# A change to a kernel

A Trainium2 kernel in Tile. Each change is traced through the code before it is run; then its result is given, and at the end why.

## The inputs

From the reference program:

~~~python
D_MODEL = 1024
BATCH = 1
SEQ = 256
DEPTH = 2
EPS = 1e-6
NEG_BIG = -1e30
CONV_A_WIDTH = D_MODEL
CONV_A_K = 3
ATTN_HEADS = 16
HEAD_DIM = 64
ATTN_WIDTH = ATTN_HEADS * HEAD_DIM
ROT_DIM = HEAD_DIM // 4
ROPE_THETA = 500000.0
DILATED_PATTERNS = ((128, 1), (512, 4), (2048, 16))
Q_BLOCK = 128
SSD_EXPAND = 2
SSD_WIDTH = SSD_EXPAND * D_MODEL
SSD_HEAD_DIM = 64
SSD_HEADS = SSD_WIDTH // SSD_HEAD_DIM
SSD_GROUPS = 4
SSD_STATE = 128
SSD_CONV_K = 5
SSD_CHUNK = 128
SSD_CONV_DIM = SSD_WIDTH + 2 * SSD_GROUPS * SSD_STATE
N_BRANCH = 3
D_FF = 4 * D_MODEL
IN_SIZES = (3 * CONV_A_WIDTH, 3 * ATTN_WIDTH, SSD_WIDTH, SSD_CONV_DIM, 2 * SSD_HEADS, N_BRANCH * D_MODEL)
D_IN_PROJ = 3 * CONV_A_WIDTH + 3 * ATTN_WIDTH + SSD_WIDTH + SSD_CONV_DIM + 2 * SSD_HEADS + N_BRANCH * D_MODEL
kernel_name = "hybrid_conv_dilattn_ssd_encoder"
_drawn_inputs = setup_inputs
def setup_inputs(seed: int = 0) -> dict:
    key = jax.random.key(seed)
    ks = jax.random.split(key, 20)
    f32 = jnp.float32
    nrm = lambda k, shape, scale: jax.random.normal(k, shape, f32) * scale
    x = jax.random.normal(ks[0], (BATCH, SEQ, D_MODEL), f32)
    offsets = jax.random.randint(ks[1], (BATCH, 1), 0, 1024, dtype=jnp.int32)
    positions = offsets + jnp.arange(SEQ, dtype=jnp.int32)[None, :]
    dt_init = jnp.exp(jax.random.uniform(ks[9], (DEPTH, 2, SSD_HEADS), f32, math.log(1e-3), math.log(1e-1)))
    return {
        "x": x,
        "positions": positions,
        "mix_norm_w": 1.0 + nrm(ks[2], (DEPTH, D_MODEL), 0.02),
        "w_in": nrm(ks[3], (DEPTH, D_MODEL, D_IN_PROJ), D_MODEL ** -0.5),
        "conv_a_w": nrm(ks[4], (DEPTH, CONV_A_K, CONV_A_WIDTH), CONV_A_K ** -0.5),
        "w_a_out": nrm(ks[5], (DEPTH, CONV_A_WIDTH, D_MODEL), CONV_A_WIDTH ** -0.5),
        "w_b_out": nrm(ks[6], (DEPTH, ATTN_WIDTH, D_MODEL), ATTN_WIDTH ** -0.5),
        "ssd_conv_w": nrm(ks[7], (DEPTH, SSD_CONV_K, SSD_CONV_DIM), SSD_CONV_K ** -0.5),
        "ssd_conv_b": nrm(ks[8], (DEPTH, SSD_CONV_DIM), 0.02),
        "ssd_a_log": jnp.log(jax.random.uniform(ks[10], (DEPTH, 2, SSD_HEADS), f32, 1.0, 16.0)),
        "ssd_dt_bias": dt_init + jnp.log(-jnp.expm1(-dt_init)),
        "ssd_d": 1.0 + nrm(ks[11], (DEPTH, SSD_HEADS), 0.02),
        "ssd_norm_w": 1.0 + nrm(ks[12], (DEPTH, SSD_WIDTH), 0.02),
        "w_c_out": nrm(ks[13], (DEPTH, SSD_WIDTH, D_MODEL), SSD_WIDTH ** -0.5),
        "w_o": nrm(ks[14], (DEPTH, D_MODEL, D_MODEL), D_MODEL ** -0.5),
        "mlp_norm_w": 1.0 + nrm(ks[15], (DEPTH, D_MODEL), 0.02),
        "w_ff1": nrm(ks[16], (DEPTH, D_MODEL, D_FF), D_MODEL ** -0.5),
        "w_ff2": nrm(ks[17], (DEPTH, D_FF, D_MODEL), D_FF ** -0.5),
        "final_norm_w": 1.0 + nrm(ks[18], (D_MODEL,), 0.02),
    }
def setup_inputs(seed=0):
    import zlib
    import numpy as np
    out = dict(_drawn_inputs(seed))
    spreads = {}
    factors = {'ssd_conv_b': 3.032, 'ssd_d': 8.0, 'ssd_norm_w': 4.662, 'final_norm_w': 2.91}
    for name, (base, spread) in spreads.items():
        noise = np.random.default_rng([zlib.crc32(name.encode()), seed]).standard_normal(out[name].shape)
        drawn = base * np.exp(spread * noise) if base else spread * noise
        out[name] = __import__('jax').numpy.asarray(drawn.astype(out[name].dtype))
    for name, factor in factors.items():
        out[name] = (out[name] * factor).astype(out[name].dtype)
    return out
~~~

## The kernel

This version passes the check below.

~~~python
import math
from contextlib import ExitStack
import numpy as np
import concourse.bass as bass
import concourse.tile as tile
from concourse import mybir
from concourse._compat import with_exitstack
F32 = mybir.dt.float32
F32R = mybir.dt.float32r
I32 = mybir.dt.int32
AF = mybir.ActivationFunctionType
ALU = mybir.AluOpType
PSUM = bass.MemoryType.PSUM
P = 128
D = 1024
S = 256
DEPTH = 2
KT = 8
HEADS = 16
FF = 4 * D
EPS = 1e-6
C_MIXW, C_MLPW, C_CONVA, C_SCW, C_SCB, C_SNW, C_SD, C_DTB, C_ALOG, C_SGN = (
    0, 8, 16, 40, 160, 184, 200, 216, 217, 218)
NSMALL = 219
K_ID, K_CNT, K_TRI, K_MSK, K_SEL, K_INVF, K_ROT, K_ROTC, K_RSGN = (
    0, 128, 640, 1152, 1408, 1472, 1473, 1474, 1475)
NCONST = 1476
SWAP = [j + 8 if j < 8 else j - 8 if j < 16 else j for j in range(32)]
TWO_PI = 2.0 * math.pi
PRIO_W = 300
def _bits(v, n):
    m, e = math.frexp(v)
    return math.ldexp(round(m * 2.0**n), e - n)
PI_1 = _bits(TWO_PI, 11)
PI_2 = _bits(TWO_PI - PI_1, 11)
PI_3 = TWO_PI - PI_1 - PI_2
@with_exitstack
def trunk_kernel(ctx: ExitStack, tc: tile.TileContext, xT, pos, wst, wdt, small, fin, consts, out):
    nc = tc.nc
    PE, ACT, DVE, POOL = nc.tensor, nc.scalar, nc.vector, nc.gpsimd
    cpool = ctx.enter_context(tc.tile_pool(name="cpool", bufs=1))
    b8 = ctx.enter_context(tc.tile_pool(name="b8", bufs=10))
    wraw = ctx.enter_context(tc.tile_pool(name="wraw", bufs=5))
    wspl = ctx.enter_context(tc.tile_pool(name="wspl", bufs=3))
    tmp = ctx.enter_context(tc.tile_pool(name="tmp", bufs=1))
    psp = ctx.enter_context(tc.tile_pool(name="psp", bufs=1, space=PSUM))
    x = cpool.tile([P, KT, S], F32, name="x")
    cst = cpool.tile([P, NCONST], F32, name="cst")
    sm = [cpool.tile([P, NSMALL], F32, name=f"sm{l}") for l in range(DEPTH)]
    finw = cpool.tile([P, KT], F32, name="finw")
    posi = cpool.tile([P, S], I32, name="posi")
    nc.scalar.dma_start(sm[0], small[0])
    nc.scalar.dma_start(cst, consts)
    nc.gpsimd.dma_start(posi, pos.to_broadcast([P, S]))
    nc.gpsimd.dma_start(sm[1], small[1])
    nc.gpsimd.dma_start(finw, fin)
    ident = cst[:, K_ID : K_ID + 128]
    cntm = cst[:, K_CNT : K_CNT + 512].rearrange("p (q k) -> p q k", q=2)
    tri = cst[:, K_TRI : K_TRI + 512].rearrange("p (j l) -> p j l", j=4)
    mskL = cst[:, K_MSK : K_MSK + 128]
    mskU = cst[:, K_MSK + 128 : K_MSK + 256]
    ones = cpool.tile([P, 2], F32, name="ones")
    nc.gpsimd.memset(ones, 1.0)
    epsc = cpool.tile([P, 1], F32, name="epsc")
    nc.gpsimd.memset(epsc, EPS)
    sel = cpool.tile([P, 64], F32R, name="sel")
    ACT.copy(sel, cst[:, K_SEL : K_SEL + 64])
    cosT = cpool.tile([P, S], F32, name="cosT")
    sinT = cpool.tile([P, S], F32, name="sinT")
    def bank(tag, bufs):
        return psp.tile([P, 512], F32, name=tag, tag=tag, bufs=bufs)
    class Stream:
        def __init__(self, n_pairs, src):
            self.src, self.n = src, 2 * n_pairs
            self.i = 0
        def _split(self, rawap):
            wh = wspl.tile([P, 1024], F32R, name="wh")
            wl = wspl.tile([P, 1024], F32R, name="wl")
            ACT.copy(wh, rawap)
            DVE.tensor_tensor(wl, rawap, wh.bitcast(F32), ALU.subtract)
            return wh, wl
        def next(self):
            with tc.high_priority(offset=PRIO_W):
                return self._next()
        def _next(self):
            raw = wraw.tile([P, 1024], F32, name="raw")
            nc.sync.dma_start(raw, self.src[self.i // 2][:, (self.i % 2) * 1024 : (self.i % 2) * 1024 + 1024])
            self.i += 1
            return self._split(raw)
    def split_to(dst_h, dst_l, src):
        ACT.copy(dst_h, src)
        DVE.tensor_tensor(dst_l, src, dst_h.bitcast(F32), ALU.subtract)
    def mm3(ps, w, r, kts, first, last):
        wh, wl = (t.rearrange("p (k c) -> p k c", k=8) for t in w)
        rh, rl = r
        n = len(kts)
        for i, kt in enumerate(kts):
            PE.matmul(ps, wh[:, i, :], rh[:, kt, :], start=first and i == 0, stop=False)
            PE.matmul(ps, wh[:, i, :], rl[:, kt, :], start=False, stop=False)
            PE.matmul(ps, wl[:, i, :], rh[:, kt, :], start=False, stop=last and i == n - 1)
    K8 = list(range(8))
    def chunk(st, ps, half, r):
        mm3(ps[:, half * 256 : half * 256 + 256], st.next(), r, K8, True, True)
    class Squares:
        def __init__(self):
            self.acc = None
        def add(self, c):
            sq = tmp.tile([P, 512], F32, name="sq", tag="t2", bufs=5)
            ACT.activation(sq, c, AF.Square)
            if self.acc is None:
                self.acc = tmp.tile([P, 512], F32, name="sqa", bufs=2)
                self.first = sq
                self.n = 1
            elif self.n == 1:
                DVE.tensor_tensor(self.acc, self.first, sq, ALU.add)
                self.n = 2
            else:
                DVE.tensor_tensor(self.acc, self.acc, sq, ALU.add)
        def mean(self, n, sqrt):
            ps = bank("pt", 1)
            for t in range(2):
                for h in range(2):
                    PE.matmul(ps[:, t : t + 1], self.acc[:, h * 256 + t * 128 : h * 256 + t * 128 + 128],
                              ones[:, 0:1], start=h == 0, stop=h == 1)
            ms = tmp.tile([P, 2], F32, name="ms", bufs=2)
            rs = tmp.tile([P, 2], F32, name="rs", bufs=2)
            if sqrt:
                ACT.activation(ms, ps[:, 0:2], AF.Sqrt, bias=epsc, scale=1.0 / n)
            else:
                DVE.tensor_scalar(ms, ps[:, 0:2], 1.0 / n, EPS, ALU.mult, ALU.add)
            DVE.reciprocal(rs, ms)
            return rs
    def scaled_split(dst, kt, wcol):
        h, lo = dst
        ACT.activation(h[:, kt, :], x[:, kt, :], AF.Copy, scale=wcol)
        DVE.scalar_tensor_tensor(lo[:, kt, :], x[:, kt, :], wcol, h[:, kt, :].bitcast(F32),
                                 ALU.mult, ALU.subtract)
    def bcast_tokens(rs, ps):
        for t in range(2):
            PE.matmul(ps[:, t * 128 : t * 128 + 128], rs[:, t : t + 1].to_broadcast([P, P]), ident,
                      start=True, stop=True)
    def rotary_tables():
        pf = tmp.tile([P, S], F32, name="pf", tag="rt0")
        DVE.tensor_copy(pf, posi)
        ang = tmp.tile([P, S], F32, name="ang", tag="rt1")
        DVE.tensor_scalar(ang, pf, cst[:, K_INVF : K_INVF + 1], None, ALU.mult)
        MAG = 1.5 * 2.0**23
        k = tmp.tile([P, S], F32, name="rk", tag="rt2")
        DVE.tensor_scalar(k, ang, 1.0 / TWO_PI, MAG, ALU.mult, ALU.add)
        DVE.tensor_scalar(k, k, MAG, None, ALU.subtract)
        kh = tmp.tile([P, S], F32, name="rkh", tag="rt3")
        MAG2 = MAG * 4096.0
        DVE.tensor_scalar(kh, k, MAG2, None, ALU.add)
        DVE.tensor_scalar(kh, kh, MAG2, None, ALU.subtract)
        kl = tmp.tile([P, S], F32, name="rkl", tag="rt0")
        DVE.tensor_tensor(kl, k, kh, ALU.subtract)
        for kk, c in ((kh, PI_1), (kl, PI_1), (kh, PI_2), (kl, PI_2), (k, PI_3)):
            DVE.scalar_tensor_tensor(ang, kk, -c, ang, ALU.mult, ALU.add)
        lim = 3.1415925
        DVE.tensor_scalar(ang, ang, lim, -lim, ALU.min, ALU.max)
        sn = tmp.tile([P, S], F32, name="sn", tag="rt2")
        ACT.activation(sn, ang, AF.Sin)
        DVE.tensor_scalar(sinT, sn, cst[:, K_RSGN : K_RSGN + 1], None, ALU.mult)
        DVE.scalar_tensor_tensor(ang, ang, -1.0, ang, ALU.mult, ALU.max)
        DVE.tensor_scalar(ang, ang, -1.0, math.pi / 2, ALU.mult, ALU.add)
        cs = tmp.tile([P, S], F32, name="cs", tag="rt3")
        ACT.activation(cs, ang, AF.Sin)
        DVE.tensor_scalar(cosT, cs, cst[:, K_ROT : K_ROT + 1], cst[:, K_ROTC : K_ROTC + 1], ALU.mult, ALU.add)
    def big(name, dt=F32R):
        return b8.tile([P, 8, 256], dt, name=name, tag="b8")
    def layer(l, xw, squares):
        prm = sm[l]
        def col(c, n=1):
            return prm[:, c : c + n]
        st = Stream(108, wst[l])
        bg = []
        def pump(n):
            while n > 0 and bg:
                try:
                    next(bg[0])
                    n -= 1
                except StopIteration:
                    bg.pop(0)
        rs = squares.mean(D, True)
        pn = bank("pt", 1)
        bcast_tokens(rs, pn)
        uh, ul = u = big("uh"), big("ul")
        for kt in range(KT):
            uf = tmp.tile([P, S], F32, name="uf", tag="cacc", bufs=2)
            DVE.scalar_tensor_tensor(uf, x[:, kt, :], col(C_MIXW + kt), pn[:, 0:256], ALU.mult, ALU.mult)
            split_to(uh[:, kt, :], ul[:, kt, :], uf)
        if l == 0:
            rotary_tables()
        v = big("v", F32)
        vv = v.rearrange("p a b -> p (a b)").rearrange("p (t c) -> p t c", t=2)
        for c in range(4):
            ps = bank("mm", 3)
            wA, wB = st.next(), st.next()
            for t in range(2):
                o_ = ps[:, t * 256 : t * 256 + 256]
                for kb, (wh, wl) in enumerate((wA, wB)):
                    whv = wh.rearrange("p (k c) -> p k c", k=4)
                    wlv = wl.rearrange("p (k c) -> p k c", k=4)
                    for k in range(4):
                        kt = 4 * kb + k
                        us = slice(t * 128, t * 128 + 128)
                        PE.matmul(o_, xw[0][:, kt, us], whv[:, k, :], start=kt == 0, stop=False)
                        PE.matmul(o_, xw[0][:, kt, us], wlv[:, k, :], start=False, stop=False)
                        PE.matmul(o_, xw[1][:, kt, us], whv[:, k, :], start=False, stop=kt == 7)
            for t in range(2):
                ACT.activation(vv[:, t, c * 256 : c * 256 + 256], ps[:, t * 256 : t * 256 + 256], AF.Copy,
                               scale=rs[:, t : t + 1])
        bh = big("bh")
        bl = big("bl")
        def attention(c, qk):
            po = None
            for j in range(2):
                rows = slice(j * 64, j * 64 + 64)
                sp = bank("s", 1)
                for t in range(2):
                    PE.matmul(sp[:, t * 256 : t * 256 + 256], qk[rows, 0, t * 128 : t * 128 + 128],
                              qk[rows, 1, :], start=True, stop=True)
                sc = tmp.tile([P, 2, 256], F32, name="sc", bufs=2)
                mx = tmp.tile([P, 2], F32, name="mx", bufs=2)
                den = tmp.tile([P, 2], F32, name="den", bufs=2)
                rden = tmp.tile([P, 2], F32, name="rden", bufs=2)
                for t in range(2):
                    DVE.tensor_tensor_reduce(sc[:, t, :], sp[:, t * 256 : t * 256 + 256], cntm[:, t, :],
                                             1.0, -3.0e38, ALU.add, ALU.max, mx[:, t : t + 1])
                DVE.tensor_scalar(mx, mx, -0.125, None, ALU.mult)
                pr = sc
                for t in range(2):
                    ACT.activation(pr[:, t, :], sc[:, t, :], AF.Exp, bias=mx[:, t : t + 1], scale=0.125,
                                   accum_out=den[:, t : t + 1])
                DVE.reciprocal(rden, den)
                for t in range(2):
                    DVE.tensor_scalar(pr[:, t, :], pr[:, t, :], rden[:, t : t + 1], None, ALU.mult)
                tp_ = bank("pt", 1)
                for kb in range(2):
                    for t in range(2):
                        PE.transpose(tp_[:, kb * 256 + t * 128 : kb * 256 + t * 128 + 128],
                                     pr[:, t, kb * 128 : kb * 128 + 128], ident)
                prt = tmp.tile([P, 512], F32, name="prt", bufs=2)
                ACT.copy(prt, tp_)
                if po is None:
                    po = bank("oy", 1)
                hd = 2 * c + j
                for kb in range(2):
                    PE.matmul(po[rows, 0:256], vv[:, kb, hd * 64 : hd * 64 + 64],
                              prt[:, kb * 256 : kb * 256 + 256], start=kb == 0, stop=kb == 1)
                if j == 0:
                    yield
            ACT.copy(bh[:, c, :], po[:, 0:256])
            DVE.tensor_tensor(bl[:, c, :], po[:, 0:256], bh[:, c, :].bitcast(F32), ALU.subtract)
            yield
        for c in range(8):
            ps = bank("mm", 3)
            for h in range(2):
                chunk(st, ps, h, u)
            psv = ps.rearrange("p (h s) -> p h s", h=2)
            qk = tmp.tile([P, 2, 256], F32, name="qk", bufs=2)
            sw = tmp.tile([P, 2, 256], F32, name="sw", tag="t2", bufs=5)
            cosb = cosT.unsqueeze(1).to_broadcast([P, 2, 256])
            sinb = sinT.unsqueeze(1).to_broadcast([P, 2, 256])
            DVE.tensor_tensor(qk, psv, cosb, ALU.mult)
            DVE.stream_shuffle(sw, psv, SWAP)
            DVE.tensor_tensor(sw, sw, sinb, ALU.mult)
            DVE.tensor_tensor(qk, qk, sw, ALU.add)
            bg.append(attention(c, qk))
            pump(1)
        rdt = wraw.tile([P, 1024], F32, name="raw")
        nc.sync.dma_start(rdt, wdt[l])
        wd = st._split(rdt)
        ps = bank("mm", 3)
        mm3(ps[:, 0:256], wd, u, K8, True, True)
        dtcol = tmp.tile([P, 1], F32, name="dtcol", bufs=2)
        ACT.activation(dtcol, col(C_ALOG), AF.Exp)
        DVE.tensor_tensor(dtcol, dtcol, col(C_SGN), ALU.mult)
        r_ = tmp.tile([P, S], F32, name="dt_r", tag="rt0")
        DVE.tensor_scalar(r_, ps[:, 0:256], col(C_DTB), None, ALU.add)
        ab = tmp.tile([P, S], F32, name="dt_ab", tag="rt1")
        DVE.scalar_tensor_tensor(ab, r_, -1.0, r_, ALU.mult, ALU.max)
        ex = tmp.tile([P, S], F32, name="dt_ex", tag="rt2")
        ACT.activation(ex, ab, AF.Exp, scale=-1.0)
        DVE.tensor_scalar(ab, ex, 2.0, None, ALU.add)
        rc = tmp.tile([P, S], F32, name="dt_rc", tag="rt3")
        DVE.reciprocal(rc, ab)
        z_ = ex
        DVE.tensor_tensor(z_, ex, rc, ALU.mult)
        w_ = tmp.tile([P, S], F32, name="dt_w", tag="rt1")
        DVE.tensor_tensor(w_, z_, z_, ALU.mult)
        pl = tmp.tile([P, S], F32, name="dt_p", tag="rt3")
        DVE.tensor_scalar(pl, w_, 1.0 / 15.0, None, ALU.mult)
        for c in (13.0, 11.0, 9.0, 7.0, 5.0, 3.0):
            DVE.scalar_tensor_tensor(pl, pl, 1.0 / c, w_, ALU.add, ALU.mult)
        DVE.scalar_tensor_tensor(pl, pl, 1.0, z_, ALU.add, ALU.mult)
        DVE.tensor_scalar(r_, r_, 0.0, None, ALU.max)
        DVE.scalar_tensor_tensor(pl, pl, 2.0, r_, ALU.mult, ALU.add)
        DVE.tensor_scalar(pl, pl, dtcol, None, ALU.mult)
        tp = bank("pt", 1)
        for t in range(2):
            PE.transpose(tp[:, t * 128 : t * 128 + 128], pl[:, t * 128 : t * 128 + 128], ident)
        tpv = tp[:, 0:256].rearrange("p (t c) -> p t c", t=2)
        dtt = tmp.tile([P, 2, 128], F32, name="dtt")
        DVE.tensor_scalar(dtt[:, :, 0:64], tpv[:, :, 0:64], 1.18e-38, None, ALU.max)
        DVE.tensor_copy(dtt[:, :, 64:128], tpv[:, :, 64:128])
        lnd = tmp.tile([P, 2, 64], F32, name="lnd")
        ACT.activation(lnd, dtt[:, :, 0:64], AF.Ln)
        pc = bank("pt", 1)
        pcv = pc[:, 0:128].rearrange("p (t c) -> p t c", t=2)
        for t in range(2):
            for d in range(2):
                PE.matmul(pcv[:, t, d * 32 : d * 32 + 32], tri[:, 2 * d + t, :],
                          dtt[:, t, 64 + d * 32 : 96 + d * 32], start=True, stop=True)
        cst2 = tmp.tile([P, 2, 128], F32, name="cum2")
        bs = tmp.tile([P, 2, 64], F32, name="bs")
        DVE.tensor_tensor(bs, lnd, pcv, ALU.subtract)
        chr_ = tmp.tile([P, 2, 64], F32R, name="chr")
        ACT.copy(chr_, pcv)
        DVE.tensor_copy(cst2[:, :, 0:64], chr_.bitcast(F32))
        DVE.tensor_tensor(cst2[:, :, 64:128], pcv, chr_.bitcast(F32), ALU.subtract)
        tp2 = bank("pt", 1)
        for t in range(2):
            PE.transpose(tp2[:, t * 128 : t * 128 + 128], cst2[:, t, :], ident)
        chl = tmp.tile([P, S], F32R, name="chl")
        ACT.copy(chl, tp2[:, 0:256])
        xs = [big(f"xs{i}", F32) for i in range(2)]
        def xsr(ct):
            return xs[ct // 8][:, ct % 8, :]
        def conv5(raw, wct, dst):
            acc = tmp.tile([P, S], F32, name="cacc", bufs=2)
            wc = C_SCW + 5 * wct
            DVE.tensor_scalar(acc, raw, col(wc + 2), col(C_SCB + wct), ALU.mult, ALU.add)
            for j in (0, 1, 3, 4):
                lo, hi = max(0, 2 - j), min(S, S + 2 - j)
                DVE.scalar_tensor_tensor(acc[:, lo:hi], raw[:, lo + j - 2 : hi + j - 2], col(wc + j),
                                         acc[:, lo:hi], ALU.mult, ALU.add)
            ACT.activation(dst, acc, AF.Silu)
        yb = {}
        def ssd_group(g, bc):
            xt = tmp.tile([P, 2, 512], F32, name="xt", bufs=1)
            for t in range(2):
                tx = bank("pt", 1)
                for j in range(4):
                    PE.transpose(tx[:, j * 128 : j * 128 + 128],
                                 xsr(4 * g + j)[:, t * 128 : 128 + t * 128], ident)
                ACT.copy(xt[:, t, :], tx)
            pb = bank("fb", 2)
            for t in range(2):
                PE.matmul(pb[:, t * 256 : t * 256 + 256], bc[:, 0, t * 128 : t * 128 + 128], bc[:, 1, :],
                          start=True, stop=True)
            cb = tmp.tile([P, 512], F32, name="cb", bufs=2)
            ACT.copy(cb, pb)
            yield
            for hp in range(4):
                ct = 4 * g + hp
                py = bank("oy", 1)
                for j in range(2):
                    h = 2 * ct + j
                    fb = bank("fb", 2)
                    PE.matmul(fb[:, 0:256], sel[:, h : h + 1].to_broadcast([P, P]), chl, start=True, stop=True)
                    PE.matmul(fb[:, 256:512], sel[:, 32 + h : 33 + h].to_broadcast([P, P]), chl,
                              start=True, stop=True)
                    lg = tmp.tile([P, 512], F32, name="lg", bufs=2)
                    for t in range(2):
                        sl_ = slice(t * 128, t * 128 + 128)
                        DVE.scalar_tensor_tensor(lg[:, sl_], fb[:, sl_], bs[:, t, h : h + 1], mskL,
                                                 ALU.add, ALU.add)
                        su = slice(256 + t * 128, 384 + t * 128)
                        DVE.scalar_tensor_tensor(lg[:, su], fb[:, su], bs[:, t, 32 + h : 33 + h], mskU,
                                                 ALU.add, ALU.add)
                    a = tmp.tile([P, 512], F32, name="a", bufs=2)
                    ACT.activation(a[:, 128:256], fb[:, 128:256], AF.Exp, bias=bs[:, 0, h : h + 1])
                    ACT.activation(a[:, 256:384], fb[:, 256:384], AF.Exp, bias=bs[:, 1, 32 + h : 33 + h])
                    ACT.activation(lg, lg, AF.Exp)
                    DVE.tensor_tensor(a.rearrange("p (q l) -> p q l", q=4)[:, 0::3, :],
                                      lg[:, 0:256].rearrange("p (q l) -> p q l", q=2),
                                      lg[:, 256:512].rearrange("p (q l) -> p q l", q=2), ALU.add)
                    DVE.tensor_tensor(a, a, cb, ALU.mult)
                    for t in range(2):
                        PE.matmul(py[j * 64 : j * 64 + 64, 0:256],
                                  xt[:, t, hp * 128 + j * 64 : hp * 128 + j * 64 + 64],
                                  a[:, t * 256 : t * 256 + 256], start=t == 0, stop=t == 1)
                    if j == 0:
                        yield
                xv = xsr(ct)
                DVE.scalar_tensor_tensor(xv, xv, col(C_SD + ct), py[:, 0:256], ALU.mult, ALU.add)
                yield
        for g in range(4):
            bc = tmp.tile([P, 2, 256], F32, name="bc", bufs=4)
            for q in range(3):
                ps = bank("mm", 3)
                for h in range(2):
                    chunk(st, ps, h, u)
                    pump(1)
                psv = ps.rearrange("p (h s) -> p h s", h=2)
                if q == 0:
                    ACT.copy(bc, psv)
                    conv5(bc[:, 0, :], 16 + g, bc[:, 0, :])
                    conv5(bc[:, 1, :], 20 + g, bc[:, 1, :])
                else:
                    c0 = 4 * g + 2 * (q - 1)
                    ACT.copy(xs[c0 // 8][:, c0 % 8 : c0 % 8 + 2, :], psv)
                    for h in range(2):
                        conv5(xsr(c0 + h), c0 + h, xsr(c0 + h))
            yb[g] = bc
        bg.extend(ssd_group(g, yb[g]) for g in range(4))
        ah = big("ah")
        al = big("al")
        for c2 in range(4):
            pss = []
            for q in range(3):
                ps = bank("mm", 3)
                for h in range(2):
                    chunk(st, ps, h, u)
                    pump(1)
                psv = ps.rearrange("p (h s) -> p h s", h=2)
                if q == 0:
                    bg_ = tmp.tile([P, 2, 256], F32, name="bga", tag="t2", bufs=5)
                    ACT.copy(bg_, psv)
                elif q == 1:
                    cg = tmp.tile([P, 2, 256], F32, name="cga", tag="t2", bufs=5)
                    ACT.copy(cg, psv)
                else:
                    cx = tmp.tile([P, 2, 256], F32, name="cx", tag="t2", bufs=5)
                    DVE.tensor_tensor(cx, psv, cg, ALU.mult)
                    ca = cg
                    for h in range(2):
                        wc = C_CONVA + 3 * (2 * c2 + h)
                        DVE.tensor_scalar(ca[:, h, :], cx[:, h, :], col(wc + 1), None, ALU.mult)
                        DVE.scalar_tensor_tensor(ca[:, h, 1:S], cx[:, h, 0 : S - 1], col(wc),
                                                 ca[:, h, 1:S], ALU.mult, ALU.add)
                        DVE.scalar_tensor_tensor(ca[:, h, 0 : S - 1], cx[:, h, 1:S], col(wc + 2),
                                                 ca[:, h, 0 : S - 1], ALU.mult, ALU.add)
                    DVE.tensor_tensor(ca, ca, bg_, ALU.mult)
                    split_to(ah[:, 2 * c2 : 2 * c2 + 2, :], al[:, 2 * c2 : 2 * c2 + 2, :], ca)
        mix = big("mix", F32)
        def gate(dst, npump):
            pg = bank("mm", 3)
            for h in range(2):
                chunk(st, pg, h, u)
                pump(npump)
            ACT.activation(dst, pg.rearrange("p (h s) -> p h s", h=2), AF.Tanh, scale=0.5)
        def branch(r, nkb, first, npump, gates=None):
            for c2 in range(4):
                if gates is None:
                    th = tmp.tile([P, 2, 256], F32, name="th", tag="t2", bufs=5)
                    gate(th, npump)
                else:
                    th = gates[:, 2 * c2 : 2 * c2 + 2, :]
                py = bank("mm", 3)
                for h in range(2):
                    o_ = py[:, h * 256 : h * 256 + 256]
                    for kb in range(nkb):
                        mm3(o_, st.next(), r[kb], K8, kb == 0, kb == nkb - 1)
                        pump(npump)
                pyv = py.rearrange("p (h s) -> p h s", h=2)
                m = mix[:, 2 * c2 : 2 * c2 + 2, :]
                if first:
                    DVE.scalar_tensor_tensor(m, th, 1.0, pyv, ALU.add, ALU.mult)
                else:
                    DVE.scalar_tensor_tensor(th, th, 1.0, pyv, ALU.add, ALU.mult)
                    DVE.tensor_tensor(m, m, th, ALU.add)
        branch([(ah, al)], 1, True, 1)
        branch([(bh, bl)], 1, False, 1)
        gc = big("gc", F32)
        for c2 in range(4):
            gate(gc[:, 2 * c2 : 2 * c2 + 2, :], 1)
        pump(1000)
        ch = [big(f"ch{i}") for i in range(2)]
        cl = [big(f"cl{i}") for i in range(2)]
        for g in range(4):
            xg = xs[g // 2][:, (4 * g) % 8 : (4 * g) % 8 + 4, :]
            for q in range(2):
                ps = bank("mm", 3)
                for h in range(2):
                    chunk(st, ps, h, u)
                sz = tmp.tile([P, 2, 256], F32, name="th", tag="t2", bufs=5)
                ACT.activation(sz, ps.rearrange("p (h s) -> p h s", h=2), AF.Silu)
                xq = xg[:, 2 * q : 2 * q + 2, :]
                DVE.tensor_tensor(xq, xq, sz, ALU.mult)
            sq = Squares()
            for q in range(2):
                sq.add(xg[:, 2 * q : 2 * q + 2, :])
            rs = sq.mean(512, True)
            pn = bank("pt", 1)
            bcast_tokens(rs, pn)
            for j in range(4):
                ct = 4 * g + j
                xv = xg[:, j, :]
                DVE.scalar_tensor_tensor(xv, xv, col(C_SNW + ct), pn[:, 0:256], ALU.mult, ALU.mult)
                split_to(ch[ct // 8][:, ct % 8, :], cl[ct // 8][:, ct % 8, :], xv)
        branch([(ch[0], cl[0]), (ch[1], cl[1])], 2, False, 0, gc)
        mh = big("mh")
        ml = big("ml")
        for c2 in range(4):
            m = mix[:, 2 * c2 : 2 * c2 + 2, :]
            hh = mh[:, 2 * c2 : 2 * c2 + 2, :]
            ACT.mul(hh, m, 0.5)
            DVE.scalar_tensor_tensor(ml[:, 2 * c2 : 2 * c2 + 2, :], m, 0.5, hh.bitcast(F32),
                                     ALU.mult, ALU.subtract)
        xm = big("xh"), big("xl")
        sq = Squares()
        for c2 in range(4):
            ps = bank("mm", 3)
            for h in range(2):
                chunk(st, ps, h, (mh, ml))
            xv = x[:, 2 * c2 : 2 * c2 + 2, :]
            DVE.tensor_tensor(xv, xv, ps.rearrange("p (h s) -> p h s", h=2), ALU.add)
            for kt in (2 * c2, 2 * c2 + 1):
                scaled_split(xm, kt, col(C_MLPW + kt))
            sq.add(xv)
        rs = sq.mean(D, False)
        pn = bank("pt", 1)
        bcast_tokens(rs, pn)
        r2 = tmp.tile([P, S], F32, name="r2", tag="rt0")
        ACT.copy(r2, pn[:, 0:256])
        sh = [big(f"sh{i}") for i in range(4)]
        sl = [big(f"sl{i}") for i in range(4)]
        for c2 in range(16):
            ps = bank("mm", 3)
            for h in range(2):
                chunk(st, ps, h, xm)
            r1 = tmp.tile([P, 2, 256], F32, name="th", tag="t2", bufs=5)
            ACT.activation(r1, ps.rearrange("p (h s) -> p h s", h=2), AF.Relu)
            hs = sh[c2 // 4][:, (2 * c2) % 8 : (2 * c2) % 8 + 2, :]
            ls = sl[c2 // 4][:, (2 * c2) % 8 : (2 * c2) % 8 + 2, :]
            ACT.activation(hs, r1, AF.Square)
            DVE.tensor_tensor(r1, r1, r1, ALU.mult)
            DVE.tensor_tensor(ls, r1, hs.bitcast(F32), ALU.subtract)
        r2b = r2.unsqueeze(1).to_broadcast([P, 2, 256])
        nxt = (big("xwh"), big("xwl")) if l + 1 < DEPTH else None
        squares = Squares()
        for c2 in range(4):
            ps = bank("mm", 3)
            for h in range(2):
                for kb in range(4):
                    mm3(ps[:, h * 256 : h * 256 + 256], st.next(), (sh[kb], sl[kb]), K8, kb == 0, kb == 3)
            t2 = tmp.tile([P, 2, 256], F32, name="th", tag="t2", bufs=5)
            DVE.tensor_tensor(t2, ps.rearrange("p (h s) -> p h s", h=2), r2b, ALU.mult)
            xv = x[:, 2 * c2 : 2 * c2 + 2, :]
            DVE.tensor_tensor(xv, xv, t2, ALU.add)
            if nxt:
                for kt in (2 * c2, 2 * c2 + 1):
                    scaled_split(nxt, kt, sm[l + 1][:, C_MIXW + kt : C_MIXW + kt + 1])
            squares.add(xv)
        return nxt, squares
    xw = big("xwh"), big("xwl")
    squares = Squares()
    for c2 in range(4):
        nc.sync.dma_start(x[:, 2 * c2 : 2 * c2 + 2, :], xT[:, 2 * c2 : 2 * c2 + 2, :])
        for kt in (2 * c2, 2 * c2 + 1):
            scaled_split(xw, kt, sm[0][:, C_MIXW + kt : C_MIXW + kt + 1])
        squares.add(x[:, 2 * c2 : 2 * c2 + 2, :])
    for l in range(DEPTH):
        xw, squares = layer(l, xw, squares)
    rs = squares.mean(D, True)
    pn = bank("pt", 1)
    bcast_tokens(rs, pn)
    for kt in range(KT):
        DVE.scalar_tensor_tensor(x[:, kt, :], x[:, kt, :], finw[:, kt : kt + 1], pn[:, 0:256],
                                 ALU.mult, ALU.mult)
        if kt % 2:
            eng = nc.sync if kt % 4 == 1 else nc.scalar
            eng.dma_start(out[:, kt - 1 : kt + 1, :], x[:, kt - 1 : kt + 1, :])
def _blocks(w):
    k, n = w.shape
    return w.reshape(k // 1024, 8, P, n // P, P).transpose(3, 0, 2, 1, 4)
def _weight_stream(w_in, w_a, w_b, w_c, w_o, w1, w2):
    seq = []
    oa, oq, oz, ox, og = 0, 3072, 6144, 8192, 11328
    inb = {o: _blocks(w_in[:, o : o + n])[:, 0] for o, n in
           ((oa, 3072), (oq, 2048), (oz, 2048), (ox, 3072), (og, 3072))}
    wv = w_in[:, oq + 2048 : oq + 3072].reshape(2, 4, P, 4, 256).transpose(3, 0, 2, 1, 4)
    for c in range(4):
        seq += [wv[c, 0], wv[c, 1]]
    for c in range(8):
        seq += [inb[oq][c], inb[oq][8 + c]]
    xb = inb[ox]
    for g in range(4):
        seq += [xb[16 + g], xb[20 + g]] + [xb[4 * g + i] for i in range(4)]
    for c in range(4):
        for q in range(3):
            seq += [inb[oa][8 * q + 2 * c], inb[oa][8 * q + 2 * c + 1]]
    def branch(gi, w):
        wb = _blocks(w)
        for c in range(4):
            if gi < 2:
                seq.extend([inb[og][8 * gi + 2 * c], inb[og][8 * gi + 2 * c + 1]])
            for h in range(2):
                seq.extend(list(wb[2 * c + h]))
    branch(0, w_a)
    branch(1, w_b)
    seq += list(inb[og][16:24])
    seq += list(inb[oz])
    branch(2, w_c)
    for w in (w_o, w1, w2):
        wb = _blocks(w)
        for c in range(wb.shape[0]):
            seq += list(wb[c])
    n = len(seq)
    out = np.empty((n // 2, P, 2, 1024), np.float32)
    for i, b in enumerate(seq):
        out[i // 2, :, i % 2, :] = b.reshape(P, 1024)
    return out.reshape(n // 2, P, 2048)
def _constants():
    c = np.zeros((P, NCONST), np.float32)
    i = np.arange(P)
    c[:, K_ID : K_ID + 128] = np.eye(P)
    q = np.arange(S)[:, None]
    k = np.arange(S)[None, :]
    cnt = (np.abs(q - k) <= 64).astype(np.int64) + (q % 4 == k % 4) + (q % 16 == k % 16)
    lg = np.where(cnt > 0, 8.0 * np.log(np.maximum(cnt, 1)), -1e30).astype(np.float32)
    c[:, K_CNT : K_CNT + 512] = lg.reshape(2, P, S).transpose(1, 0, 2).reshape(P, 512)
    t, l = i[:, None], i[None, :]
    for j, m in enumerate((-(t > l).astype(np.float32), t <= l, t >= l, -(t < l).astype(np.float32))):
        c[:, K_TRI + 128 * j : K_TRI + 128 * j + 128] = m
    c[:, K_MSK : K_MSK + 128] = np.where(l >= t, 0.0, -1e30)
    c[:, K_MSK + 128 : K_MSK + 256] = np.where(l <= t, 0.0, -1e30)
    c[:, K_SEL : K_SEL + 64] = np.concatenate([np.eye(64), np.eye(64)])
    inv = np.array([1.0, 0.1939227432012558, 0.03760603070259094, 0.007292664609849453, 0.0014142135623842478,
                    0.00027424818836152554, 5.3182957344688475e-05, 1.0313385246263351e-05], np.float32)
    d = i % 64
    rot = d < 16
    c[:, K_INVF] = np.where(rot, inv[d % 8], 0.0)
    c[:, K_ROT] = rot
    c[:, K_ROTC] = ~rot
    c[:, K_RSGN] = np.where(d < 8, -1.0, np.where(rot, 1.0, 0.0))
    return c
def _cm(v):
    return np.moveaxis(v.reshape(v.shape[:-1] + (-1, P)), -1, 0)
def kernel(**inputs):
    import concourse.bacc as bacc
    from concourse.bass_utils import run_bass_kernel_spmd
    a = {k: np.asarray(v) for k, v in inputs.items()}
    wst = np.stack([
        _weight_stream(a["w_in"][l], a["w_a_out"][l], a["w_b_out"][l], a["w_c_out"][l], a["w_o"][l],
                       a["w_ff1"][l], a["w_ff2"][l]) for l in range(DEPTH)])
    dtw = a["w_in"][:, :, 11264:11328]
    dtw = np.concatenate([dtw, dtw], axis=2)
    wdt = np.stack([_blocks(dtw[l])[0, 0].reshape(P, 1024) for l in range(DEPTH)])
    small = np.zeros((DEPTH, P, NSMALL), np.float32)
    for l in range(DEPTH):
        s = small[l]
        s[:, C_MIXW : C_MIXW + 8] = _cm(a["mix_norm_w"][l])
        s[:, C_MLPW : C_MLPW + 8] = _cm(a["mlp_norm_w"][l])
        s[:, C_CONVA : C_CONVA + 24] = _cm(a["conv_a_w"][l]).transpose(0, 2, 1).reshape(P, 24)
        s[:, C_SCW : C_SCW + 120] = _cm(a["ssd_conv_w"][l]).transpose(0, 2, 1).reshape(P, 120)
        s[:, C_SCB : C_SCB + 24] = _cm(a["ssd_conv_b"][l])
        s[:, C_SNW : C_SNW + 16] = _cm(a["ssd_norm_w"][l])
        s[:, C_SD : C_SD + 16] = _cm(np.repeat(a["ssd_d"][l], 64))
        s[:, C_DTB] = np.tile(a["ssd_dt_bias"][l].reshape(64), 2)
        s[64:, C_ALOG] = a["ssd_a_log"][l].reshape(64)
        s[:64, C_SGN] = 1.0
        s[64:, C_SGN] = -1.0
    fin = np.ascontiguousarray(_cm(a["final_norm_w"]))
    xT = np.ascontiguousarray(a["x"][0].T.reshape(KT, P, S).transpose(1, 0, 2))
    pos = np.ascontiguousarray(a["positions"].reshape(1, S))
    feeds = [("xT", xT), ("pos", pos), ("wst", wst), ("wdt", wdt), ("small", small), ("fin", fin),
             ("consts", _constants())]
    nc = bacc.Bacc("TRN2", target_bir_lowering=False, num_devices=1)
    arrays, args = {}, []
    for name, arr in feeds:
        arr = np.ascontiguousarray(arr)
        arrays[f"in_{name}_dram"] = arr
        args.append(nc.dram_tensor(f"in_{name}_dram", arr.shape, mybir.dt.from_np(arr.dtype),
                                   kind="ExternalInput").ap())
    args.append(nc.dram_tensor("out_0_dram", (P, KT, S), F32, kind="ExternalOutput").ap())
    with tile.TileContext(nc) as tc:
        trunk_kernel(tc, *args)
    r = run_bass_kernel_spmd(nc, [arrays], core_ids=[0])
    o = np.asarray(r.results[0]["out_0_dram"]).reshape(P, KT, S)
    return np.ascontiguousarray(o.transpose(2, 1, 0).reshape(1, S, D))
~~~

## The check

Each version is built for the chip and then run in the instruction-level simulator with its race detector on. The run must end, and the outputs must be finite and agree with the reference within bounds. A version can fail by a data race, a semaphore race, a deadlock, NaN or inf, wrong values, a read of memory that it has not written, or a refusal by the build. The simulator fills memory that was never written with NaN and refuses most reads of bytes that still belong to an earlier tile. Tile gives a tile its slot at its first write; tiles of one tag take their slots in the order in which the code first writes them, while other ready work may be reordered; a deadlock over slots is found when the kernel is built.

## Change 1, to the kernel above

~~~diff
--- before.py
+++ after.py
@@ -57,14 +57,17 @@
     ident = cst[:, K_ID : K_ID + 128]
     cntm = cst[:, K_CNT : K_CNT + 512].rearrange("p (q k) -> p q k", q=2)
     tri = cst[:, K_TRI : K_TRI + 512].rearrange("p (j l) -> p j l", j=4)
-    mskL = cst[:, K_MSK : K_MSK + 128]
-    mskU = cst[:, K_MSK + 128 : K_MSK + 256]
     ones = cpool.tile([P, 2], F32, name="ones")
     nc.gpsimd.memset(ones, 1.0)
     epsc = cpool.tile([P, 1], F32, name="epsc")
     nc.gpsimd.memset(epsc, EPS)
     sel = cpool.tile([P, 64], F32R, name="sel")
     ACT.copy(sel, cst[:, K_SEL : K_SEL + 64])
+    identr = cpool.tile([P, P], F32R, name="identr")
+    ACT.copy(identr, ident)
+    mskr = cpool.tile([P, 4, P], F32R, name="mskr")
+    for j in range(4):
+        ACT.copy(mskr[:, j, :], cst[:, K_MSK + 128 * (j // 2) : K_MSK + 128 * (j // 2) + 128])
     cosT = cpool.tile([P, S], F32, name="cosT")
     sinT = cpool.tile([P, S], F32, name="sinT")
     def bank(tag, bufs):
@@ -210,64 +213,6 @@
             for t in range(2):
                 ACT.activation(vv[:, t, c * 256 : c * 256 + 256], ps[:, t * 256 : t * 256 + 256], AF.Copy,
                                scale=rs[:, t : t + 1])
-        bh = big("bh")
-        bl = big("bl")
-        def attention(c, qk):
-            po = None
-            for j in range(2):
-                rows = slice(j * 64, j * 64 + 64)
-                sp = bank("s", 1)
-                for t in range(2):
-                    PE.matmul(sp[:, t * 256 : t * 256 + 256], qk[rows, 0, t * 128 : t * 128 + 128],
-                              qk[rows, 1, :], start=True, stop=True)
-                sc = tmp.tile([P, 2, 256], F32, name="sc", bufs=2)
-                mx = tmp.tile([P, 2], F32, name="mx", bufs=2)
-                den = tmp.tile([P, 2], F32, name="den", bufs=2)
-                rden = tmp.tile([P, 2], F32, name="rden", bufs=2)
-                for t in range(2):
-                    DVE.tensor_tensor_reduce(sc[:, t, :], sp[:, t * 256 : t * 256 + 256], cntm[:, t, :],
-                                             1.0, -3.0e38, ALU.add, ALU.max, mx[:, t : t + 1])
-                DVE.tensor_scalar(mx, mx, -0.125, None, ALU.mult)
-                pr = sc
-                for t in range(2):
-                    ACT.activation(pr[:, t, :], sc[:, t, :], AF.Exp, bias=mx[:, t : t + 1], scale=0.125,
-                                   accum_out=den[:, t : t + 1])
-                DVE.reciprocal(rden, den)
-                for t in range(2):
-                    DVE.tensor_scalar(pr[:, t, :], pr[:, t, :], rden[:, t : t + 1], None, ALU.mult)
-                tp_ = bank("pt", 1)
-                for kb in range(2):
-                    for t in range(2):
-                        PE.transpose(tp_[:, kb * 256 + t * 128 : kb * 256 + t * 128 + 128],
-                                     pr[:, t, kb * 128 : kb * 128 + 128], ident)
-                prt = tmp.tile([P, 512], F32, name="prt", bufs=2)
-                ACT.copy(prt, tp_)
-                if po is None:
-                    po = bank("oy", 1)
-                hd = 2 * c + j
-                for kb in range(2):
-                    PE.matmul(po[rows, 0:256], vv[:, kb, hd * 64 : hd * 64 + 64],
-                              prt[:, kb * 256 : kb * 256 + 256], start=kb == 0, stop=kb == 1)
-                if j == 0:
-                    yield
-            ACT.copy(bh[:, c, :], po[:, 0:256])
-            DVE.tensor_tensor(bl[:, c, :], po[:, 0:256], bh[:, c, :].bitcast(F32), ALU.subtract)
-            yield
-        for c in range(8):
-            ps = bank("mm", 3)
-            for h in range(2):
-                chunk(st, ps, h, u)
-            psv = ps.rearrange("p (h s) -> p h s", h=2)
-            qk = tmp.tile([P, 2, 256], F32, name="qk", bufs=2)
-            sw = tmp.tile([P, 2, 256], F32, name="sw", tag="t2", bufs=5)
-            cosb = cosT.unsqueeze(1).to_broadcast([P, 2, 256])
-            sinb = sinT.unsqueeze(1).to_broadcast([P, 2, 256])
-            DVE.tensor_tensor(qk, psv, cosb, ALU.mult)
-            DVE.stream_shuffle(sw, psv, SWAP)
-            DVE.tensor_tensor(sw, sw, sinb, ALU.mult)
-            DVE.tensor_tensor(qk, qk, sw, ALU.add)
-            bg.append(attention(c, qk))
-            pump(1)
         rdt = wraw.tile([P, 1024], F32, name="raw")
         nc.sync.dma_start(rdt, wdt[l])
         wd = st._split(rdt)
@@ -360,19 +305,17 @@
                     fb = bank("fb", 2)
                     PE.matmul(fb[:, 0:256], sel[:, h : h + 1].to_broadcast([P, P]), chl, start=True, stop=True)
                     PE.matmul(fb[:, 256:512], sel[:, 32 + h : 33 + h].to_broadcast([P, P]), chl,
-                              start=True, stop=True)
-                    lg = tmp.tile([P, 512], F32, name="lg", bufs=2)
-                    for t in range(2):
-                        sl_ = slice(t * 128, t * 128 + 128)
-                        DVE.scalar_tensor_tensor(lg[:, sl_], fb[:, sl_], bs[:, t, h : h + 1], mskL,
-                                                 ALU.add, ALU.add)
-                        su = slice(256 + t * 128, 384 + t * 128)
-                        DVE.scalar_tensor_tensor(lg[:, su], fb[:, su], bs[:, t, 32 + h : 33 + h], mskU,
-                                                 ALU.add, ALU.add)
+                              start=False, stop=True, skip_group_check=True)
                     a = tmp.tile([P, 512], F32, name="a", bufs=2)
                     ACT.activation(a[:, 128:256], fb[:, 128:256], AF.Exp, bias=bs[:, 0, h : h + 1])
                     ACT.activation(a[:, 256:384], fb[:, 256:384], AF.Exp, bias=bs[:, 1, 32 + h : 33 + h])
-                    ACT.activation(lg, lg, AF.Exp)
+                    PE.matmul(fb, identr, mskr.rearrange("p j l -> p (j l)"), start=False, stop=True,
+                              skip_group_check=True)
+                    lg = tmp.tile([P, 512], F32, name="lg", bufs=2)
+                    for d in range(2):
+                        for t in range(2):
+                            q = slice((2 * d + t) * 128, (2 * d + t) * 128 + 128)
+                            ACT.activation(lg[:, q], fb[:, q], AF.Exp, bias=bs[:, t, 32 * d + h : 32 * d + h + 1])
                     DVE.tensor_tensor(a.rearrange("p (q l) -> p q l", q=4)[:, 0::3, :],
                                       lg[:, 0:256].rearrange("p (q l) -> p q l", q=2),
                                       lg[:, 256:512].rearrange("p (q l) -> p q l", q=2), ALU.add)
@@ -392,7 +335,6 @@
                 ps = bank("mm", 3)
                 for h in range(2):
                     chunk(st, ps, h, u)
-                    pump(1)
                 psv = ps.rearrange("p (h s) -> p h s", h=2)
                 if q == 0:
                     ACT.copy(bc, psv)
@@ -404,6 +346,64 @@
                     for h in range(2):
                         conv5(xsr(c0 + h), c0 + h, xsr(c0 + h))
             yb[g] = bc
+        bh = big("bh")
+        bl = big("bl")
+        def attention(c, qk):
+            po = None
+            for j in range(2):
+                rows = slice(j * 64, j * 64 + 64)
+                sp = bank("s", 1)
+                for t in range(2):
+                    PE.matmul(sp[:, t * 256 : t * 256 + 256], qk[rows, 0, t * 128 : t * 128 + 128],
+                              qk[rows, 1, :], start=True, stop=True)
+                sc = tmp.tile([P, 2, 256], F32, name="sc", bufs=2)
+                mx = tmp.tile([P, 2], F32, name="mx", bufs=2)
+                den = tmp.tile([P, 2], F32, name="den", bufs=2)
+                rden = tmp.tile([P, 2], F32, name="rden", bufs=2)
+                for t in range(2):
+                    DVE.tensor_tensor_reduce(sc[:, t, :], sp[:, t * 256 : t * 256 + 256], cntm[:, t, :],
+                                             1.0, -3.0e38, ALU.add, ALU.max, mx[:, t : t + 1])
+                DVE.tensor_scalar(mx, mx, -0.125, None, ALU.mult)
+                pr = sc
+                for t in range(2):
+                    ACT.activation(pr[:, t, :], sc[:, t, :], AF.Exp, bias=mx[:, t : t + 1], scale=0.125,
+                                   accum_out=den[:, t : t + 1])
+                DVE.reciprocal(rden, den)
+                for t in range(2):
+                    DVE.tensor_scalar(pr[:, t, :], pr[:, t, :], rden[:, t : t + 1], None, ALU.mult)
+                tp_ = bank("pt", 1)
+                for kb in range(2):
+                    for t in range(2):
+                        PE.transpose(tp_[:, kb * 256 + t * 128 : kb * 256 + t * 128 + 128],
+                                     pr[:, t, kb * 128 : kb * 128 + 128], ident)
+                prt = tmp.tile([P, 512], F32, name="prt", bufs=2)
+                ACT.copy(prt, tp_)
+                if po is None:
+                    po = bank("oy", 1)
+                hd = 2 * c + j
+                for kb in range(2):
+                    PE.matmul(po[rows, 0:256], vv[:, kb, hd * 64 : hd * 64 + 64],
+                              prt[:, kb * 256 : kb * 256 + 256], start=kb == 0, stop=kb == 1)
+                if j == 0:
+                    yield
+            ACT.copy(bh[:, c, :], po[:, 0:256])
+            DVE.tensor_tensor(bl[:, c, :], po[:, 0:256], bh[:, c, :].bitcast(F32), ALU.subtract)
+            yield
+        for c in range(8):
+            ps = bank("mm", 3)
+            for h in range(2):
+                chunk(st, ps, h, u)
+            psv = ps.rearrange("p (h s) -> p h s", h=2)
+            qk = tmp.tile([P, 2, 256], F32, name="qk", bufs=2)
+            sw = tmp.tile([P, 2, 256], F32, name="sw", tag="t2", bufs=5)
+            cosb = cosT.unsqueeze(1).to_broadcast([P, 2, 256])
+            sinb = sinT.unsqueeze(1).to_broadcast([P, 2, 256])
+            DVE.tensor_tensor(qk, psv, cosb, ALU.mult)
+            DVE.stream_shuffle(sw, psv, SWAP)
+            DVE.tensor_tensor(sw, sw, sinb, ALU.mult)
+            DVE.tensor_tensor(qk, qk, sw, ALU.add)
+            bg.append(attention(c, qk))
+            pump(3)
         bg.extend(ssd_group(g, yb[g]) for g in range(4))
         ah = big("ah")
         al = big("al")
@@ -574,11 +574,11 @@
     wv = w_in[:, oq + 2048 : oq + 3072].reshape(2, 4, P, 4, 256).transpose(3, 0, 2, 1, 4)
     for c in range(4):
         seq += [wv[c, 0], wv[c, 1]]
-    for c in range(8):
-        seq += [inb[oq][c], inb[oq][8 + c]]
     xb = inb[ox]
     for g in range(4):
         seq += [xb[16 + g], xb[20 + g]] + [xb[4 * g + i] for i in range(4)]
+    for c in range(8):
+        seq += [inb[oq][c], inb[oq][8 + c]]
     for c in range(4):
         for q in range(3):
             seq += [inb[oa][8 * q + 2 * c], inb[oa][8 * q + 2 * c + 1]]
~~~

### Trace

**Step 1. The hunks.**
- Hunk 1: drops `mskL`, `mskU`; adds `identr` [128,128] F32R and `mskr` [128,4,128] F32R in `cpool`, written by ACT copies from `cst`.
- Hunk 2: removes `bh`, `bl`, `attention` and the q/k loop from before the dt section (tags b8, mm, s, pt, oy, qk, t2).
- Hunk 3: in `ssd_group`, the second `fb` matmul gets `start=False`; the four DVE mask adds go; a PE matmul adds `mskr` over the whole `fb` bank; four ACT Exp write `lg`.
- Hunk 4: removes `pump(1)` from the xs/bc loop.
- Hunk 5: reinserts the attention block after that loop, with `pump(3)`.
- Hunk 6: the host stream puts the xb blocks ahead of the q/k blocks.

**Step 2. New constants.** `mskr[:, j, :]` reads column `K_MSK + 128*(j//2)`: j=0,1 read 1152..1279 (old `mskL`), j=2,3 read 1280..1407 (old `mskU`). This is the old layout of `lg`: L, L, U, U. All four slices and `identr` are written before any layer. No use of `mskL` or `mskU` remains. ACT writing F32R from an SBUF fp32 source has the same form as the `sel` copy. Growth is 512 + 2048 bytes per partition.

**Step 3. Space.** Per partition: b8 10×8 KiB = 80 KiB; wraw 20 KiB; wspl `wh`, `wl` 3×4 KiB each = 24 KiB; cpool about 19 + 2.5 KiB. In tmp: t2 10, sqa 4, rt0..3 4, cacc 2, sc 4, prt 4, qk 4, xt 4, cb 4, lg 4, a 4, bc 8, dtt/lnd/cum2/bs/chr/chl 4.5, small items under 1 KiB, about 61 KiB. The total is about 207 KiB, near the ≈208 KiB limit, so bytes follow.
- b8 81920 + wraw 20480 + wspl 24576 = 126976.
- cpool: x 8192, cst 5904→5920, sm 2×896, finw 32, posi 1024, ones 32, epsc 32, sel 256, cosT/sinT 2048 = 19328; with the new 2560, 21888.
- tmp: 60.5 KiB = 61952, plus ms, rs, mx, den, rden, dtcol at 2×32 each = 384, gives 62336.
- Sum: 211200 against about 212,800, a margin of about 1,600 bytes. It fits, narrowly. PSUM: pt 1, mm 3, s 1, oy 1, fb 2 = 8 banks, unchanged.

**Step 4. Written-bits in `fb`.** The Trainium skill, "PSUM — Partial Sum Buffer", states that a first matmul clears the bits of the whole bank on the written quadrants, and that a later one overwrites where the bit is clear and adds where it is set.
- Matmul 1, `start=True`, columns 0:256, 128 partitions: clears the bank's bits, sets 0:256.
- Matmul 2, `start=False`, columns 256:512: bits clear, so it overwrites and sets them.
- Matmul 3, `PE.matmul(fb, identr, mskr...)`, 512 columns, one bank: all bits set, so it adds the mask.

With `start=True` on matmul 2 the first half would have been overwritten; the edit to `start=False` closes that. Matmuls complete in program order by the same page. The two live `fb` tiles hold separate banks. The keyword `skip_group_check` is new; its definition is not printed.

**Step 5. Values.** Do the unmasked reads come before the mask is added? The reads `fb[:, 128:256]` and `fb[:, 256:384]` for `a` are written before matmul 3, so Tile draws a write-after-read edge, and the `lg` reads take a read-after-write edge. Bias columns: (d=0,t=0) q=0:128, `bs[:,0,h]`; (0,1) q=128:256, `bs[:,1,h]`; (1,0) q=256:384, `bs[:,0,32+h]`; (1,1) q=384:512, `bs[:,1,32+h]`. These equal the removed lines. Mask entries 0 add exactly; about −1e30 gives Exp = 0. The product identity × mask has 0 × (−1e30) = 0 terms, all finite. All 512 columns of `lg` are written.

**Step 6. Stream order.** Kernel: v 8 blocks, then dt from `wdt`, then per group 3×2 chunks = 24 blocks, then 16 q/k blocks, then conv A. Host: 8, then `xb[16+g], xb[20+g]` and four xs blocks per group, then `inb[oq][c], inb[oq][8+c]`. The two agree block for block.

**Step 7. Removed `pump(1)`.** `bg` is empty during the xs/bc loop now, so the call had nothing to do.

**Step 8. Pump counting in the q/k loop.** Each `attention` yields twice; `StopIteration` costs no count. c=0: two yields, stop, `bg` empty. c=1 through c=7 behave alike, so every generator is finished inside its trip. `qk` (bufs 2), `po` (oy) and `s` are released each trip. `bh`, `bl` and every read of `v` are traced before `ah`.

**Step 9. SSD generators.** Each group yields 1 + 4×2 = 9 times, 36 in all. Conv A pumps 24; branch A pumps 4×(2+2) = 16, which drains them at the twelfth. `bc` has four slots for four tiles. `py` on tag oy starts after the last `po`. `cb`, `xt`, `bs`, `chl` have their readers traced before any reuse. `pb` and `fb` share two slots as before, and `fb` is still released inside one step, now by ACT reads. Matmul 3 waits on two ACT reads that depend on matmul 1, matmul 2, `bs` and a slot of `a`, whose earlier readers are traced before; no cycle forms.

**Step 10. b8 slots, ten.** First writes in layer 0: xwh, xwl, uh, ul, v (5). `xw` ends with the v loop. Then xs0, xs1, bh, bl: live uh, ul, v, xs0, xs1, bh, bl = 7. `v` ends at c=7. ah, al: 8 live; mix: 9. Before the change the same point held uh, ul, bh, bl, xs0, xs1, ah, al, mix = 9. After branch A, ah and al go, after branch B bh and bl; gc, ch, cl give at most uh, ul, xs0, xs1, mix, gc and four more = 10, unchanged. Only the order among bh, bl, xs0, xs1 moved; these are writes six to nine either way, so even under rotation the set of slots is the same. In layer 1 they wait only for tiles of layer 0 or `xw`, whose readers are all traced earlier.

**Step 11. Tags rt0..3 and pt.** In layer 0 the dt section now follows the v loop directly. `r_` (rt0) waits for `kl`, `ab` for `ang`, `ex` for `sn`, `rc` for `cs`; all readers sit in `rotary_tables`, traced earlier. `cosT` and `sinT` are written before the q/k loop. On pt, `tp`, `pc`, `tp2` follow `pn`, whose reads end in the `uf` loop, and attention's `tp_` follows `tp2`, read by `ACT.copy(chl, ...)`.

**Step 12. Weighing.** No step reached a certain fault. The riskiest new access is the accumulating mask matmul onto `fb` after two ACT reads; it is closed by `start=False` on the second `fb` matmul and by the traced order of the reads. Remaining risks, in order of meeting: a build refusal over the margin of about 1,600 bytes or over the 512-column F32R matmul continuing a stopped group, then a simulator objection to that group. The forecast is a pass.

Verdict before the run: it passes the check (chance of passing: 77 in 100).

### Result

The version passed the check.

## Why change 1 passed

A near version produced NaN or inf:

~~~text
NonfiniteError: dt.float32@fb_2681_set+128:[[512, 128], [1, 128]]_acted has 1653 nonfinite elements, 10.089111328125%
~~~

From that version to this one:

~~~diff
--- before.py
+++ after.py
@@ -306,5 +306,5 @@
                     PE.matmul(fb[:, 0:256], sel[:, h : h + 1].to_broadcast([P, P]), chl, start=True, stop=True)
                     PE.matmul(fb[:, 256:512], sel[:, 32 + h : 33 + h].to_broadcast([P, P]), chl,
-                              start=True, stop=True)
+                              start=False, stop=True, skip_group_check=True)
                     a = tmp.tile([P, 512], F32, name="a", bufs=2)
                     ACT.activation(a[:, 128:256], fb[:, 128:256], AF.Exp, bias=bs[:, 0, h : h + 1])
~~~

The weakest place is the mask add in `ssd_group`: `PE.matmul(fb, identr, mskr.rearrange("p j l -> p (j l)"), start=False, ...)` must add onto all 512 columns of `fb`. The Trainium skill, "PSUM — Partial Sum Buffer", gives the deciding rule: a first matmul clears the written-bits of the whole bank on the quadrants it writes, and a later matmul adds where the bit is set and overwrites where it is clear. The matmul into `fb[:, 0:256]` clears the bank; the one into `fb[:, 256:512]` now has `start=False`, so it overwrites its own columns and leaves the bits of 0:256 set.

The near version keeps `start=True` there. The bits of 0:256 are cleared, so the mask matmul replaces the cumulative sums with the mask alone. Unmasked entries become Exp of `bs` = `lnd` − `pcv`. For d=0, t=1, `tri` is `t <= l` over negative terms, so the bias grows large and positive and Exp overflows. The message fits: an activation on `fb` at offset 128, 128 columns wide, with 1653 of 16384 elements nonfinite. It is the `lg` Exp: the `a[:, 128:256]` Exp reads before the mask matmul, and clearing the bits leaves its data as in the version that passed. The count fits too: the unmasked entries (`l >= t`) of the last 57 rows number 57 × 58 / 2 = 1653. The starting kernel has the same `start=True` line; nothing accumulated onto `fb` afterwards, because VectorE added the masks. Behaviour on the chip: not run.

The trace in hindsight. The forecast was right. Step 4 decided it: it followed the written-bits through the three `fb` matmuls and named `start=False` on the second as the closing line, which the near version's run confirms. Step 3's byte sum recounts to 211200, but rested on guessed padding and the approximate usable limit; step 4 left `skip_group_check` undefined, its definition not being printed. The pass settles both build doubts of step 12, the space margin and the 512-column F32R matmul continuing a stopped group, and the simulator's acceptance of that group.

To carry over. When a change adds a matmul that accumulates over a PSUM bank filled by several earlier matmuls on the same quadrants, check that only the first of them has `start=True`, since a later start clears the written-bits of the whole bank on the quadrants it writes and turns the add onto the earlier columns into an overwrite.
